# Transformer layer with rotary attention, gated linear recurrence and routed experts

A Trainium2 kernel in raw Bass, and a series of changes to it. Each change is traced through the code, then its result is given.

The kernel takes two sequences through normalisation and an input projection, then a convolution with a gated recurrence beside rotary attention, an output projection, and an expert feed-forward whose outputs are scatter-added into `y`. Each engine has one in-order program; the Python lists `steps` and `attn` give the compute engines the same order of stages. Operands are split into a high part (scalar copy to `F32R`) and a low rest (vector or Pool subtraction), and `product` accumulates three matmuls in PSUM. In the expert phase weight rows pass through `SPLIT = 6` slots of `e_hi` and `e_lo`, numbered 24 per expert, while `row_hi`, `row_lo` and `row_used` count rows copied, subtracted and consumed. Tensors sit at fixed SBUF offsets, so explicit semaphores alone order engines and DMAs.

## The inputs

The reference program's inputs, by name, type and shape:

~~~text
x_prompt: float32 [1, 512, 1024]
x_sample: float32 [1, 512, 1024]
norm1_g: float32 [1, 1024]
w_in: float32 [1, 1024, 1792]
q_norm_g: float32 [1, 64]
k_norm_g: float32 [1, 64]
conv_w: float32 [1, 4, 512]
conv_b: float32 [1, 512]
lru_w_r: float32 [1, 2, 8, 64, 64]
lru_b_r: float32 [1, 2, 512]
lru_w_i: float32 [1, 2, 8, 64, 64]
lru_b_i: float32 [1, 2, 512]
lru_lambda: float32 [1, 2, 512]
w_out: float32 [1, 1024, 1024]
norm2_g: float32 [1, 1024]
router_w: float32 [1, 1024, 16]
exp_w_gate: float32 [1, 16, 1024, 1024]
exp_w_up: float32 [1, 16, 1024, 1024]
exp_w_down: float32 [1, 16, 1024, 1024]
~~~

## The kernel

This version passes the check below. Parts that the changes do not touch are left out, as marked.

~~~python
from contextlib import ExitStack
import concourse.bass as bass
from concourse import mybir
F32 = mybir.dt.float32
F32R = mybir.dt.float32r
U32 = mybir.dt.uint32
ALU = mybir.AluOpType
ACT = mybir.ActivationFunctionType
AX_X = mybir.AxisListType.X
P = 128
SEQS = 2
GRID_W = 64
ROPE_THETA = 10000.0
EPS = 1e-6
LRU_C = 8.0
CONV_LEFT = 2
def layer_program(nc, x0, x1, norm1_g, w_in, q_norm_g, k_norm_g, conv_w, conv_b, lru_w_r, lru_b_r,
                  lru_w_i, lru_b_i, lru_lambda, w_out, norm2_g, router_w, w_gate, w_up, w_down,
                  rope_cos, rope_sin, y):
    S, D = x0.shape[1], x0.shape[2]
    T = SEQS * S
    NB = T // P
    BPS = S // P
    KC = D // P
    HD = q_norm_g.shape[1]
    LRU_W = lru_lambda.shape[2]
    CT = LRU_W // P
    ATTN_W = D - LRU_W
    HQ = ATTN_W // HD
    KV_W = (w_in.shape[2] - ATTN_W - 2 * LRU_W) // 2
    QKV = ATTN_W + 2 * KV_W
    TAPS = conv_w.shape[1]
    BD = lru_w_r.shape[3]
    KVH = KV_W // HD
    E = router_w.shape[2]
    CAP = 2 * S // E
    assert SEQS * CAP == P and HD * 2 == P
    h2_rows = nc.dram_tensor("h2_rows", (T, D), F32, kind="Internal").ap()
    GW = 256
    XR0, GATE0 = QKV, QKV + LRU_W
    GROUPS = [("xr", 0, XR0), ("xr", 2, XR0 + GW), ("qkv", 2 * GW, 2 * GW), ("qkv", 0, 0), ("qkv", GW, GW),
              ("gate", 0, GATE0), ("gate", 2, GATE0 + GW)]
    NG = len(GROUPS)
    GATE_G = NG - 2
    JOBS = 4
    ctx = ExitStack()
    sem = lambda name: ctx.enter_context(nc.semaphore(name))
    base = -(-nc.sbuf_base // 64) * 64
    K = 1024
    def at(name, offset, shape, dt):
        return nc.alloc_sbuf_tensor_at(name, shape, dt, offset=base + offset)
# ... lines 52 to 55 left out
    SM = 2560
# ... lines 57 to 62 left out
    V_CONVW, V_CONVB, V_BR, V_BI, V_LAM = 0, 16, 20, 28, 36
# ... lines 64 to 71 left out
    XP = S + TAPS - 1
# ... lines 73 to 93 left out
    VW = (2 * KVH + 1) * HD
    v_hi = at("v_hi", R1 + 80 * K, [P, NB, VW], F32R)
    v_lo = at("v_lo", R1 + 90 * K, [P, NB, VW], F32R)
    QK = ATTN_W + KV_W
    NH = HQ + KVH
# ... lines 99 to 103 left out
    PROB_SLOTS = 10
# ... lines 105 to 119 left out
    QUIET = R1 + 48 * K
# ... lines 121 to 128 left out
    mixL_lo = at("mixL_lo", SM, [P, CT, T], F32R)
    wo_at = [SM + 16 * K + 8 * K * k for k in range(3)] + [R1 + 102 * K + 8 * K * k for k in range(3)] + [
        R1 + 64 * K + 8 * K * k for k in range(2)]
    wo_hi = [at(f"wo_hi{k}", o, [P, D], F32R) for k, o in enumerate(wo_at)]
    wo_lo = [at(f"wo_lo{k}", o + 4 * K, [P, D], F32R) for k, o in enumerate(wo_at)]
    wo_raw = [at(f"wo_raw{k}", o + 4 * K, [P, D], F32) for k, o in enumerate(wo_at)]
    WO_EARLY = 6
    x_again = at("x_again", R1 + 80 * K, [P, D], F32)
    x2 = at("x2", R1 + 84 * K, [P, 2, D], F32)
    h2 = at("h2", R1 + 92 * K, [P, 2, D], F32)
    aff_work = at("aff_work", R1, [48, 2, S], F32)
    top_val = at("top_val", R1 + 4 * K, [48, CAP], F32)
    top_idx = at("top_idx", R1 + 4 * K + 256, [48, CAP], U32)
# ... lines 142 to 149 left out
    SPLIT = 6
# ... lines 151 to 163 left out
    bank = nc.alloc_psum_tensor("bank", [P, 8, 512], F32)
# ... lines 165 to 212 left out
    SEMS_OF = {"xr": xr_out, "gate": gate_out, "qkv": qkv_out}
    def evacuated(g, j):
        kind = GROUPS[g][0]
        before = sum(GROUPS[i][0] == kind for i in range(g))
        return SEMS_OF[kind], JOBS * before + j + 1
    steps = [("sum_squares", 0)]
    for b in range(NB + 1):
        steps.append(("normalise", b))
        if b == BPS - 2:
            steps.append(("split_w", 0))
        if b == BPS - 1:
            steps.append(("vectors",))
        if b in (BPS, BPS + 2):
            steps.append(("project", 0, (b - BPS) // 2))
    steps.append(("softplus",))
    LRU_AT = {}
    for ct in range(CT):
        c = 3 + 4 * ct
        for n, step in ((c + 1, ("gates", ct, 0)), (c + 2, ("gates", ct, 1)), (c + 3, ("decay", ct)),
                        (c + 3, ("conv", ct + 1)), (c + 4, ("scan", ct))):
# ... lines 233 to 235 left out
    PREPARE = ("square", "sum", "rstd", "turn", "norm", "hi", "lo")
    PREP_FROM = 4 + 4 * CT
# ... lines 238 to 251 left out
        if 2 <= i <= BPS + 1:
            LRU_AT.setdefault(n, []).append(("lo", i - 2))
    for n in range(NG * JOBS):
        g, j = divmod(n, JOBS)
        if n >= 2:
            steps.append(("project", g, j))
        first = [step for step in LRU_AT.get(n, []) if step[0] == "scan"]
        steps += first
        if n:
            steps.append(("empty", (n - 1) // JOBS, (n - 1) % JOBS))
        if j == 0 and g + 1 < NG:
            steps.append(("split_w", g + 1))
        steps += [step for step in LRU_AT.pop(n, []) if step not in first]
    steps.append(("empty", NG - 1, JOBS - 1))
    for n in sorted(LRU_AT):
        steps += LRU_AT[n]
    HEADS = SEQS * HQ
    UNITS = HEADS * BPS
    T_LAG, V_LAG = 6, 8
    USES = 3
    attn = [(stage, n) for n in range(USES * BPS) for stage in ("transpose", "out")]
    beside = {3: [("v", 0)]}
    SPLIT_FROM = 34
    for i in range(BPS):
        b = BPS + i
        first = 2 + 7 * i
        beside.setdefault(first, []).append(("hi", b))
        beside.setdefault(first + 1, []).append(("lo", b))
        for j in range(USES):
            beside.setdefault(first + 2 + 2 * j, []).append(("transpose", USES * b + j))
            beside.setdefault(first + 3 + 2 * j, []).append(("out", USES * b + j))
    for u in range(UNITS + V_LAG + 2):
        attn.append(("slot", u))
        attn += beside.get(u, [])
        for stage, late in (("split_hi", 0), ("split_lo", 2)):
            n = u - late - SPLIT_FROM
            if n % 2 == 0 and 0 <= n // 2 < 2 * WO_EARLY:
                attn.append((stage, n // 2))
            if n % 3 == 1 and 0 <= n // 3 < 2 * CT:
                attn.append((stage, 2 * WO_EARLY + n // 3))
        k = u - (UNITS + 2)
        if 0 <= k < WO_EARLY:
            attn.append(("project_out", k))
    def pair_set(b):
        return min(b, BPS)
    def prep_bank(n):
        return 4 + n % 4 if n < USES * BPS else 7
    def prep_free(n):
        return n - 3 if n < USES * BPS else n
    PAIRS_ONE_BANK = 3
    def out_bank(pair):
        return 6 if pair < PAIRS_ONE_BANK or pair % 2 == 0 else 7
    def pair_cols(head):
        kv = head % HQ // (HQ // KVH)
        first = 2 * HD * kv + (HD if head % 2 == 0 else 0)
        return slice(first, first + 2 * HD)
    def v_of(v):
        return v[:, :, HD:HD + 2 * HD * KVH].rearrange("p b (g w) -> p b g w", g=KVH)[:, :, :, 0:HD]
    def v_in(qkv):
        return qkv[:, :, QK:QKV].rearrange("p b (g w) -> p b g w", g=KVH)
    block = ctx.enter_context(nc.Block())
    @block.sync
    def _(sp):
        rows = [(0, conv_w[0].rearrange("t (c p) -> (t c) p", p=P)), (16, conv_b[0].rearrange("(c p) -> c p", p=P)),
                (20, lru_b_r[0].rearrange("d (c p) -> (d c) p", p=P)), (28, lru_b_i[0].rearrange("d (c p) -> (d c) p", p=P)),
                (36, lru_lambda[0].rearrange("d (c p) -> (d c) p", p=P))]
        def load_w(g):
            col = GROUPS[g][2]
            sp.dma_start(w_raw[:, :, :], w_in[0, :, col:col + GW].rearrange("(k p) n -> p k n", p=P)).then_inc(wraw_loaded, 16)
        for b in range(NB):
            src = (x0 if b < BPS else x1)[0, (b % BPS) * P:(b % BPS + 1) * P, :]
            sp.dma_start(x_nat[:, b, :], src).then_inc(x_loaded[b], 16)
            if b == 0:
                sp.dma_start(g1b[:, :], norm1_g[0:1, :].to_broadcast([P, D])).then_inc(g1_loaded, 16)
            if b == 1:
                for at_row, rows_in in rows:
                    sp.dma_start(vec_rows[at_row:at_row + rows_in.shape[0], :], rows_in).then_inc(vec_loaded, 16)
            if b == BPS - 2:
                load_w(0)
        for g in range(1, NG):
            sp.wait_ge(wlo_done, g)
            load_w(g)
        sp.wait_ge(xc_done, CT)
        sp.dma_start(cos_sin[:, 0, :, :], rope_cos.rearrange("(b p) d -> p b d", p=P)).then_inc(tabs_loaded, 16)
        sp.dma_start(cos_sin[:, 1, :, :], rope_sin.rearrange("(b p) d -> p b d", p=P)).then_inc(tabs_loaded, 16)
        for i, g in enumerate((q_norm_g, k_norm_g)):
            sp.dma_start(gains[:, 2 * i, :], g[0:1, :].to_broadcast([P, HD])).then_inc(tabs_loaded, 16)
        def load_wo(k):
            sp.dma_start(wo_raw[k][:, :], w_out[0, k * P:(k + 1) * P, :]).then_inc(wo_loaded[k], 16)
        sp.wait_ge(qk_lo_done, 2 * NB)
        sp.wait_ge(v_lo_done, 1)
        for k in range(3):
            load_wo(k)
        sp.wait_ge(qkT_done, USES * NB)
        for k in range(3, WO_EARLY):
            load_wo(k)
        sp.wait_ge(scores_done, UNITS)
        for k in range(WO_EARLY, KC):
            load_wo(k)
        sp.dma_start(g2b[:, :], norm2_g[0:1, :].to_broadcast([P, D])).then_inc(consts3_loaded, 16)
        sp.dma_start(router[:, :, :], router_w[0].rearrange("(k p) e -> p k e", p=P)).then_inc(consts3_loaded, 16)
        sp.wait_ge(pv_done, UNITS)
        def load(raw, i, w, e, loaded):
            sp.dma_start(raw[:, i, :, :], w[0, e, 2 * i * P:2 * (i + 1) * P, :].rearrange("(r p) n -> p r n", p=P)
                         if isinstance(e, int) else
                         w[0, bass.ds(e, 1), 2 * i * P:2 * (i + 1) * P, :].rearrange("o (r p) n -> p (o r) n", p=P)).then_inc(loaded[i], 16)
        for b in range(NB):
            if b:
                sp.wait_ge(x2_done, b)
            sp.dma_start(x_again[:, :], (x0 if b < BPS else x1)[0, (b % BPS) * P:(b % BPS + 1) * P, :]).then_inc(xa_loaded, 16)
            if b == 0:
                for i in range(4):
                    load(raw_gate, i, w_gate, 0, gate_loaded)
            if b:
                c = b - 1
                sp.dma_start(y[c * P:(c + 1) * P, :], x2[:, c % 2, :]).then_inc(x2_stored[c % 2], 16)
                sp.wait_ge(h2_done, c + 1)
                sp.dma_start(h2_rows[c * P:(c + 1) * P, :], h2[:, c % 2, :]).then_inc(h2_stored[c % 2], 16)
        sp.wait_ge(outproj_done, NB)
        for i in range(1, 4):
            load(raw_up, i, w_up, 0, up_loaded)
        for i in range(2):
            load(raw_down, i, w_down, 0, down_loaded)
        sp.wait_ge(x2_done, NB)
        sp.dma_start(y[(NB - 1) * P:NB * P, :], x2[:, (NB - 1) % 2, :]).then_inc(x2_stored[(NB - 1) % 2], 16)
        sp.wait_ge(h2_done, NB)
        sp.dma_start(h2_rows[(NB - 1) * P:NB * P, :], h2[:, (NB - 1) % 2, :]).then_inc(h2_stored[(NB - 1) % 2], 16)
        for i in range(2):
            sp.wait_ge(x2_stored[i], 16 * (NB // 2))
            sp.wait_ge(h2_stored[i], 16 * (NB // 2))
        sp.wait_ge(h2T_done, 2 * NB)
        load(raw_up, 0, w_up, 0, up_loaded)
        for i in range(2, 4):
            load(raw_down, i, w_down, 0, down_loaded)
        def step_loads(e, first=False):
            for i in range(4):
                if first and i == 2:
                    for p in range(2):
                        sp.wait_ge(xs_loaded[p], 16)
                sp.wait_ge(row_lo, e * 24 + (2 * i + 2))
                load(raw_gate, i, w_gate, e + 1, gate_loaded)
            for i in range(0 if first else 4):
                sp.wait_ge(row_lo, e * 24 + (8 + 2 * i + 2))
                load(raw_down, i, w_down, e, down_loaded)
            for i in range(4):
                sp.wait_ge(row_lo, e * 24 + (16 + 2 * i + 2))
                load(raw_up, i, w_up, e + 1, up_loaded)
        step_loads(0, True)
        with sp.Fori(1, E - 1) as e:
            step_loads(e)
        for i in range(4):
            sp.wait_ge(row_lo, (E - 1) * 24 + 8 + 2 * i + 2)
            load(raw_down, i, w_down, E - 1, down_loaded)
    @block.gpsimd
    def _(pool):
        pool.memset(ident[:, :], 0.0).then_inc(ident_zeroed, 1)
        pool.memset(eps, EPS).then_inc(pool_ready, 1)
        pool.memset(bd_raw[:, :, :], 0.0).then_inc(pool_ready, 1)
        pool.memset(xr_pad[:, :, :, 0:CONV_LEFT], 0.0).then_inc(pool_ready, 1)
        pool.memset(xr_pad[:, :, :, CONV_LEFT + S:XP], 0.0).then_inc(pool_ready, 1)
        pool.wait_ge(ident_zeroed, 1)
        pool.affine_select(out=ident[:, :], in_=ident[:, :], compare_op=ALU.not_equal, fill=1.0, base=0,
                           pattern=[[-1, P]], channel_multiplier=1).then_inc(pool_ready, 1)
        pool.wait_ge(tabs_loaded, 4 * 16)
        quarter = HD // 4
# ... lines 417 to 429 left out
        for step in steps:
            kind, arg = step[0], step[1:]
            if kind == "turn":
                b, = arg
                if b == 0:
                    pool.wait_ge(qkv_out, 3 * JOBS)
                    pool.wait_ge(gates_done, 2 * CT)
                if b == 1:
                    pool.wait_ge(scan_done, CT)
                if b >= 2:
                    pool.wait_ge(qk_norm_done, b - 1)
# ... lines 441 to 453 left out
        for kind, n in attn:
# ... lines 455 to 458 left out
            elif kind == "slot" and 0 <= n - 1 < UNITS:
                u = n - 1
                pool.wait_ge(recip_done, u + 1)
                pool.tensor_scalar(prob[:, u % PROB_SLOTS, :], prob[:, u % PROB_SLOTS, :], row_stat[:, 2, u:u + 1], 1.0,
                                   ALU.mult, ALU.mult).then_inc(prob_done, 1)
        pool.wait_ge(scores_done, UNITS)
        pool.memset(aff_pad[:, :, :], 0.0).then_inc(pad_zeroed, 1)
        pool.wait_ge(outproj_done, NB)
        for j in range(SPLIT):
            pool.wait_ge(row_hi, j + 1)
            pool.tensor_tensor(e_lo[:, j, :], raw_gate[:, j // 2, j % 2, :], e_hi[:, j, :].bitcast(F32), ALU.subtract).then_inc(row_lo, 1)
        pool.wait_ge(routed, 2)
        for i in range(2):
            pool.wait_ge(h2_stored[i], 16 * (NB // 2))
            pool.wait_ge(x2_stored[i], 16 * (NB // 2))
        for e in range(4):
# ... lines 475 to 479 left out
            pool.sem_inc(gather_ready, 1)
            pool.indirect_dma_start(xs[:, p, :], None, h2_rows, bass.IndirectOffsetOnAxis(ap=idx_now[:, p:p + 1], axis=0)).then_inc(xs_loaded[p], 16)
        def scatter_step(e, copied):
            pool.tensor_copy(idx_now[:, 2:3], idx_all[:, bass.ds(e, 1)] if not isinstance(e, int) else idx_all[:, e:e + 1]).then_inc(idx_copied, 1)
            pool.wait_ge(idx_copied, copied)
            pool.wait_ge(ys_done, e + 2)
            pool.sem_inc(scatter_ready, 1)
            pool.indirect_dma_start(y, bass.IndirectOffsetOnAxis(ap=idx_now[:, 2:3], axis=0), ys[:, :], None, compute_op=ALU.add).then_inc(scattered, 16)
            pool.wait_ge(scattered, e * 16 + 16)
            pool.sem_inc(ys_free, 1)
        pool.sem_inc(ys_free, 1)
        with pool.Fori(0, (E - 4) // 2) as pair:
            e = pair * 2
            for parity in range(2):
# ... lines 494 to 497 left out
                pool.indirect_dma_start(xs[:, parity, :], None, h2_rows,
                                        bass.IndirectOffsetOnAxis(ap=idx_now[:, parity:parity + 1], axis=0)).then_inc(xs_loaded[parity], 16)
                scatter_step(e + parity, e * 2 + (6 + 2 * parity))
        for e in range(E - 4, E):
            scatter_step(e, 4 + 2 * (E - 4) + e - (E - 4) + 1)
    @block.scalar
    def _(act):
        def load_bd(ct):
            for d in range(2):
                for m, w in enumerate((lru_w_r, lru_w_i)):
                    for n in range(P // BD):
                        act.dma_start(bd_raw[n * BD:(n + 1) * BD, 2 * d + m, n * BD:(n + 1) * BD],
                                      w[0, d, ct * (P // BD) + n, :, :]).then_inc(bd_loaded, 16)
        def prepare(kind, n=0):
            if kind == "square":
                if n == 0:
                    act.wait_ge(qkv_out, 3 * JOBS)
                    act.wait_ge(gates_done, 2 * CT)
                if n >= 2:
                    act.wait_ge(qk_sum_done, n - 1)
                act.activation(qk_sq[:, n % 2, :], qkv[:, n, 0:QK], ACT.Square).then_inc(qk_sq_done, 1)
            elif kind == "rstd":
                act.wait_ge(qk_sum_done, NB)
                act.activation(qk_stat[:, 2, :], qk_stat[:, 0, :], ACT.Sqrt, scale=1.0 / HD, bias=eps).then_inc(qk_root_done, 1)
            elif kind == "hi":
                i = pair_set(n)
                act.wait_ge(qk_norm_done, n + 1)
                if n > BPS:
                    act.wait_ge(qkT_done, USES * n)
                act.activation(q_pair[i][:, :, 0, :].bitcast(F32R), qkv[:, n, 0:ATTN_W].rearrange("p (h d) -> p h d", h=HQ), ACT.Copy)
                for copy in range(2):
                    ins = act.activation(k_pair[i][:, :, 0, copy, :].bitcast(F32R),
                                         qkv[:, n, ATTN_W:QK].rearrange("p (h d) -> p h d", h=KVH), ACT.Copy)
                ins.then_inc(qk_hi_done, 1)
        act.wait_ge(pool_ready, 1)
        act.activation(small[:, 122:123], eps, ACT.Sqrt)
        for step in steps:
            kind, arg = step[0], step[1:]
            if kind in ("sum_squares", "normalise"):
                b = arg[0] + (kind == "normalise")
                if b < NB:
                    act.wait_ge(x_loaded[b], 16)
                    act.activation(junk[:, :], x_nat[:, b, :], ACT.Square, accum_out=sumsq1[:, b:b + 1]).then_inc(sumsq_ready, 1)
                    act.wait_ge(sumsq_ready, b + 1)
                    act.activation(root1[:, b:b + 1], sumsq1[:, b:b + 1], ACT.Sqrt, scale=1.0 / D, bias=eps).then_inc(root_ready, 1)
                if b >= 2:
                    b -= 2
                    for h in range(2):
                        act.wait_ge(xt_done, 2 * b + h + 1)
                        act.activation(hT_hi[:, 4 * h:4 * h + 4, b * P:(b + 1) * P],
                                       bank[:, 4 + 2 * (b % 2) + h, :].rearrange("p (k t) -> p k t", k=4), ACT.Copy).then_inc(ht_hi_done, 1)
            elif kind == "split_w":
                g, = arg
                act.wait_ge(wraw_loaded, 16 * (g + 1))
                if g >= 2:
                    act.wait_ge(proj_done, JOBS * (g - 1))
                act.activation(w_hi[:, g % 2, :, :], w_raw[:, :, :], ACT.Copy).then_inc(whi_done, 1)
            elif kind == "vectors":
                act.wait_ge(pool_ready, 5)
                load_bd(0)
            elif kind == "softplus":
                act.wait_ge(sp_abs_done, 1)
                act.activation(sp_exp, sp_abs, ACT.Exp, scale=-1.0).then_inc(sp_exp_done, 1)
            elif kind == "empty":
                g, j = arg
                what, c0, _ = GROUPS[g]
                if what == "gate":
                    n = JOBS * (g - GATE_G) + j
                    act.wait_ge(scan_done, CT)
                    if n >= 2:
                        act.wait_ge(gated, n - 1)
# ... lines 569 to 574 left out
            elif kind == "conv":
                ct, = arg
                act.wait_ge(bd_loaded, 8 * 16 * (ct + 1))
                if ct:
                    act.wait_ge(gates_done, 2 * ct)
                act.activation(bd_hi[:, :, :], bd_raw[:, :, :], ACT.Copy).then_inc(bd_hi_done, 1)
                act.wait_ge(xc_done, ct + 1)
                act.activation(xc_hi[:, :], xc[:, :], ACT.Copy).then_inc(xc_hi_done, 1)
                if ct + 1 < CT:
                    act.wait_ge(bd_lo_done, ct + 1)
                    load_bd(ct + 1)
            elif kind == "gates":
                ct, d = arg
                act.wait_ge(gates_done, 2 * ct + d + 1)
                if ct:
                    act.wait_ge(mult2_done, 2 * (ct - 1) + d + 1)
                act.activation(rt[d][:, :], bank[:, 4:6, :].rearrange("p a b -> p (a b)"), ACT.Sigmoid,
                               bias=vecs[:, V_BR + CT * d + ct:V_BR + CT * d + ct + 1]).then_inc(sigm_done, 1)
                if ct:
                    act.wait_ge(scan_done, ct)
                act.activation(ib[d][:, :], bank[:, 6:8, :].rearrange("p a b -> p (a b)"), ACT.Sigmoid,
                               bias=vecs[:, V_BI + CT * d + ct:V_BI + CT * d + ct + 1]).then_inc(sigm_done, 1)
            elif kind == "decay":
                ct, = arg
# ... lines 599 to 607 left out
            elif kind == "scan":
                ct, = arg
                for d in range(2):
                    act.wait_ge(mult2_done, 2 * ct + d + 1)
                    act.activation(mult[d][:, :], mult[d][:, :], ACT.Sqrt).then_inc(root_done, 1)
            elif kind in PREPARE:
                prepare(kind, *arg)
        def split_wo_hi(k, half):
            cols = slice(half * D // 2, (half + 1) * D // 2)
            act.wait_ge(wo_loaded[k], 16)
            act.activation(wo_hi[k][:, cols], wo_raw[k][:, cols], ACT.Copy).then_inc(wo_hi_done, 1)
        act.wait_ge(scan_done, CT)
        for kind, n in attn:
            if kind == "hi":
# ... lines 622 to 639 left out
            elif kind == "slot":
# ... lines 641 to 652 left out
                if u < UNITS:
                    if u == 0:
                        act.wait_ge(gated, SEQS * CT)
                    act.wait_ge(max_done, u + 1)
                    if u >= PROB_SLOTS:
# ... lines 658 to 663 left out
        for b in range(NB + 1):
            if b < NB:
# ... lines 666 to 672 left out
                act.wait_ge(sumsq2_done, b + 1)
                act.activation(root1[:, b:b + 1], sumsq1[:, b:b + 1], ACT.Sqrt, scale=1.0 / D, bias=eps).then_inc(root2_done, 1)
            if b:
                c = b - 1
# ... lines 677 to 679 left out
                        act.wait_ge(logits_done, c - 1)
                    act.activation(h2T[:, c % 2, 4 * h:4 * h + 4, :], bank[:, 4 + h, :].rearrange("p (k t) -> p k t", k=4),
                                   ACT.Copy).then_inc(h2T_out, 1)
        act.wait_ge(aff_shifted, 1)
        act.activation(aff_e[:, :, :], aff_e[:, :, :], ACT.Exp).then_inc(aff_exp_done, 1)
        def hi_row(first, m, raw, loaded, value, j, inc=1):
            row = first + (8 * m + j)
            act.wait_ge(loaded[j // 2], value)
            if isinstance(row, int) and 16 <= row < 19:
                act.wait_ge(row_used, row - 11)
            elif not (isinstance(row, int) and row < SPLIT):
                act.wait_ge(row_used, first + (8 * m + j - SPLIT + 1) if 8 * m + j - SPLIT + 1 >= 0 else first - (SPLIT - 1 - 8 * m - j))
            act.activation(e_hi[:, (8 * m + j) % SPLIT, :], raw[:, j // 2, j % 2, :], ACT.Copy).then_inc(row_hi, inc)
        def turn_hi(out, done, count, out_done):
            for h in range(2):
                act.wait_ge(done, count + (h + 1))
                act.activation(out[:, 4 * h:4 * h + 4, :], bank[:, 6 + h, :].rearrange("p (k t) -> p k t", k=4), ACT.Copy).then_inc(out_done, 1)
        def silu_of(e, used):
            act.wait_ge(row_used, used)
            act.activation(silu[:, :], bank[:, 0:2, :].rearrange("p a b -> p (a b)"), ACT.Silu).then_inc(silu_done, 1)
        def results(e):
            act.wait_ge(ys_free, e + 1)
            act.activation(ys[:, :], bank[:, 4:6, :].rearrange("p a b -> p (a b)"), ACT.Copy,
                           scale=gate_all[:, e:e + 1] if isinstance(e, int) else gate_all[:, bass.ds(e, 1)]).then_inc(ys_done, 1)
        def step_hi(e, parity):
            n = (e + 1) * 24
            for j in range(8):
                hi_row(n, 0, raw_gate, gate_loaded, (e + 2) * 16, j)
            turn_hi(hidT_hi, hidT_done, e * 2, hidT_hi_done)
            for j in range(8):
                hi_row(n, 1, raw_down, down_loaded, (e + 1) * 16, j)
                if j == 5:
                    act.wait_ge(hid_done, e + 1)
                    silu_of(e + 1, n + 8)
            return n
        act.sem_inc(ys_done, 1)
        act.wait_ge(outproj_done, NB)
        for j in range(SPLIT):
            hi_row(0, 0, raw_gate, gate_loaded, 16, j)
# ... lines 719 to 726 left out
        def step_act(e, parity, more):
            n = step_hi(e, parity)
            if more:
                turn_hi(xsT_hi[:, parity, :, :], xsT_done, (e + 2) * 2, xsT_hi_done)
            for j in range(8):
                hi_row(n, 2, raw_up, up_loaded, (e + 2) * 16, j)
                if j == 5:
                    act.wait_ge(row_used, n + 16)
                    results(e)
        with act.Fori(0, (E - 2) // 2) as pair:
            e = pair * 2
            step_act(e, 0, True)
            step_act(e + 1, 1, True)
        step_act(E - 2, 0, False)
        for j in range(2):
            hi_row(24 * E, 0, raw_down, down_loaded, 16 * E, j)
        turn_hi(hidT_hi, hidT_done, 2 * (E - 1), hidT_hi_done)
        for j in range(2, 8):
            hi_row(24 * E, 0, raw_down, down_loaded, 16 * E, j)
        act.wait_ge(row_used, 24 * E + 8)
        results(E - 1)
    @block.tensor
    def _(pe):
        def product(out, l_hi, l_lo, r_hi, r_lo, first, last):
            pe.matmul(out, l_hi, r_hi, start=first, stop=False)
            pe.matmul(out, l_hi, r_lo, start=False, stop=False)
            return pe.matmul(out, l_lo, r_hi, start=False, stop=last)
        pe.wait_ge(pool_ready, 5)
        for step in steps:
            kind, arg = step[0], step[1:]
            if kind == "normalise":
# ... lines 758 to 761 left out
                if b >= 2:
                    pe.wait_ge(ht_lo_done, 2 * (b - 1))
                for h in range(2):
                    for k in range(4):
# ... lines 766 to 772 left out
            elif kind == "project":
                g, j = arg
                what, c0, _ = GROUPS[g]
                if g == 0 and j % 2 == 0:
                    pe.wait_ge(ht_lo_done, BPS * (j + 2))
                if j == 0:
                    pe.wait_ge(wlo_done, g + 1)
# ... lines 780 to 807 left out
        def transposes(out_bank, pieces, done):
            for i, piece in enumerate(pieces):
                ins = pe.transpose(bank[:, out_bank, i * P:(i + 1) * P], piece, ident[:, :])
            ins.then_inc(done, 1)
# ... lines 812 to 901 left out
        def rows(first, m, first_bank, l_hi, l_lo, between, inc_last=1):
            for j in range(8):
                if j in between:
                    between[j]()
                pe.wait_ge(row_lo, first + (8 * m + j + 1))
                slot = (8 * m + j) % SPLIT
                for h in range(2):
                    cols = slice(h * 512, (h + 1) * 512)
                    ins = product(bank[:, first_bank + h, :], l_hi[:, j, :], l_lo[:, j, :], e_hi[:, slot, cols], e_lo[:, slot, cols],
                                  j == 0, j == 7)
                ins.then_inc(row_used, inc_last if j == 7 else 1)
        def turn_tokens(loaded, parity):
            pe.wait_ge(xs_loaded[parity], loaded)
            for h in range(2):
                transposes(6 + h, [xs[:, parity, (4 * h + i) * P:(4 * h + i + 1) * P] for i in range(4)], xsT_done)
        def turn_hidden(e):
            pe.wait_ge(hid_done, e + 1)
            for h in range(2):
                transposes(6 + h, [hid[:, (4 * h + i) * P:(4 * h + i + 1) * P] for i in range(4)], hidT_done)
# ... lines 921 to 923 left out
        def tokens_1():
            turn_tokens(16, 1)
# ... lines 926 to 930 left out
            def hidden():
                pe.wait_ge(xsT_lo_done, e * 2 + 4)
                turn_hidden(e)
            def tokens():
                turn_tokens(tokens_at(e, parity), parity)
# ... lines 936 to 942 left out
        def tokens_at(e, parity):
            return (e - parity) * 8 + 32
        with pe.Fori(0, (E - 2) // 2) as pair:
            e = pair * 2
            step_pe(e, 0, True)
            step_pe(e + 1, 1, True)
        step_pe(E - 2, 0, False)
        turn_hidden(E - 1)
        pe.wait_ge(hidT_lo_done, 2 * E)
        pe.wait_ge(ys_done, E)
        rows(24 * E, 0, 4, hidT_hi, hidT_lo, {})
    @block.vector
    def _(dve):
        own = [0]
        def link(ins):
            own[0] += 1
            ins.then_inc(dve_step, 1)
            dve.wait_ge(dve_step, own[0])
        def newton(rstd, mean_sq, tmp):
            link(dve.tensor_tensor(tmp, rstd, rstd, ALU.mult))
            link(dve.tensor_tensor(tmp, tmp, mean_sq, ALU.mult))
            link(dve.tensor_scalar(tmp, tmp, -0.5, 1.5, ALU.mult, ALU.add))
            return dve.tensor_tensor(rstd, rstd, tmp, ALU.mult)
        def prepare(kind, n=0):
            quarter = HD // 4
            if kind == "sum":
                dve.wait_ge(qk_sq_done, n + 1)
                dve.tensor_reduce(qk_stat[:, 0, n * NH:(n + 1) * NH], qk_sq[:, n % 2, :].rearrange("p (h d) -> p h d", h=NH),
                                  AX_X, ALU.add).then_inc(qk_sum_done, 1)
            elif kind == "rstd":
                dve.wait_ge(qk_sum_done, NB)
                dve.tensor_scalar(qk_stat[:, 1, :], qk_stat[:, 0, :], 1.0 / HD, EPS, ALU.mult, ALU.add)
                dve.wait_ge(qk_root_done, 1)
                link(dve.reciprocal(qk_stat[:, 3, :], qk_stat[:, 2, :]))
                newton(qk_stat[:, 3, :], qk_stat[:, 1, :], qk_stat[:, 2, :]).then_inc(qk_rstd_done, 1)
            elif kind == "turn":
                b = n
                if b == 0:
                    dve.wait_ge(tabs_done, 13)
                    dve.wait_ge(gates_done, 2 * CT)
                for i, (c0, h) in enumerate(((0, HQ), (ATTN_W, KVH))):
                    for a in range(2):
                        src = qkv[:, b, c0:c0 + h * HD].rearrange("p (h a o d) -> p h a o d", h=h, a=2, o=2)[:, :, a, ::-1, :]
                        out = swapped[b % 2][:, c0:c0 + h * HD].rearrange("p (h a o d) -> p h a o d", h=h, a=2, o=2)[:, :, a, :, :]
                        sin = tab[:, 2 * i + 1, b % BPS:b % BPS + 1, a * 2 * quarter:(a + 1) * 2 * quarter].rearrange(
                            "p b (o d) -> p b o d", o=2).to_broadcast([P, h, 2, quarter])
                        ins = dve.tensor_tensor(out, src, sin, ALU.mult)
                ins.then_inc(swapped_done, 1)
            elif kind == "norm":
                b = n
                dve.wait_ge(turned_done, 2 * (b + 1))
                dve.wait_ge(swapped_done, b + 1)
                link(dve.tensor_tensor(turned[b % 2][:, :], turned[b % 2][:, :], swapped[b % 2][:, :], ALU.add))
                dve.wait_ge(qk_rstd_done, 1)
                dve.tensor_tensor(qkv[:, b, 0:QK].rearrange("p (h d) -> p h d", h=NH), turned[b % 2][:, :].rearrange("p (h d) -> p h d", h=NH),
                                  qk_stat[:, 3, b * NH:(b + 1) * NH].unsqueeze(2).to_broadcast([P, NH, HD]),
                                  ALU.mult).then_inc(qk_norm_done, 1)
            elif kind == "lo":
                b, i = n, pair_set(n)
                qn = qkv[:, b, 0:QK].rearrange("p (h d) -> p h d", h=NH)
                dve.wait_ge(qk_norm_done, b + 1)
                dve.wait_ge(qk_hi_done, b + 1)
                dve.tensor_tensor(q_pair[i][:, :, 1, :].bitcast(F32R), qn[:, 0:HQ, :], q_pair[i][:, :, 0, :], ALU.subtract).then_inc(qk_lo_done, 1)
                for copy in range(2):
                    ins = dve.tensor_tensor(k_pair[i][:, :, 1, copy, :].bitcast(F32R), qn[:, HQ:NH, :], k_pair[i][:, :, 0, 0, :], ALU.subtract)
                ins.then_inc(qk_lo_done, 1)
        dve.wait_ge(g1_loaded, 16)
        for step in steps:
            kind, arg = step[0], step[1:]
            if kind == "normalise":
                b, = arg
                if b < NB:
                    dve.wait_ge(root_ready, b + 1)
                    dve.reciprocal(rstd1[:, b:b + 1], root1[:, b:b + 1]).then_inc(rstd_ready, 1)
                    dve.wait_ge(rstd_ready, b + 1)
                    if b >= 2:
                        dve.wait_ge(xt_done, 2 * (b - 1))
                    dve.scalar_tensor_tensor(out=x_norm[:, b % 2, :], in0=x_nat[:, b, :], scalar=rstd1[:, b:b + 1],
                                             in1=g1b[:, :], op0=ALU.mult, op1=ALU.mult).then_inc(xn_ready, 1)
                if b:
                    b -= 1
                    for h in range(2):
                        dve.wait_ge(ht_hi_done, 2 * b + h + 1)
                        out = hT_lo[:, 4 * h:4 * h + 4, b * P:(b + 1) * P]
                        dve.tensor_tensor(out, bank[:, 4 + 2 * (b % 2) + h, :].rearrange("p (k t) -> p k t", k=4),
                                          hT_hi[:, 4 * h:4 * h + 4, b * P:(b + 1) * P].bitcast(F32),
                                          ALU.subtract).then_inc(ht_lo_done, 1)
            elif kind == "split_w":
                g, = arg
                dve.wait_ge(whi_done, g + 1)
                dve.tensor_tensor(w_lo[:, g % 2, :, :], w_raw[:, :, :], w_hi[:, g % 2, :, :].bitcast(F32),
                                  ALU.subtract).then_inc(wlo_done, 1)
            elif kind == "vectors":
                dve.wait_ge(vec_t, 1)
# ... lines 1037 to 1102 left out
        def split_wo_lo(k, half):
            cols = slice(half * D // 2, (half + 1) * D // 2)
            dve.wait_ge(wo_hi_done, 2 * k + half + 1)
            dve.tensor_tensor(wo_lo[k][:, cols], wo_raw[k][:, cols], wo_hi[k][:, cols].bitcast(F32), ALU.subtract).then_inc(wo_lo_done, 1)
# ... lines 1107 to 1183 left out
        dve.tensor_copy(gate_all[:, :], bank[:, 5, E:2 * E]).then_inc(routed, 1)
        def lo_row(first, m, raw, j, inc=1):
            slot = (8 * m + j) % SPLIT
            dve.wait_ge(row_hi, first + (8 * m + j + 1))
            dve.tensor_tensor(e_lo[:, slot, :], raw[:, j // 2, j % 2, :], e_hi[:, slot, :].bitcast(F32), ALU.subtract).then_inc(row_lo, inc)
        def turn_lo(out, hi, hi_done, count, done):
            for h in range(2):
                dve.wait_ge(hi_done, count + (h + 1))
                dve.tensor_tensor(out[:, 4 * h:4 * h + 4, :], bank[:, 6 + h, :].rearrange("p (k t) -> p k t", k=4),
                                  hi[:, 4 * h:4 * h + 4, :].bitcast(F32), ALU.subtract).then_inc(done, 1)
        def hidden(e):
            dve.wait_ge(row_used, e * 24 + 24)
            dve.wait_ge(silu_done, e + 1)
            dve.tensor_tensor(hid[:, :], bank[:, 2:4, :].rearrange("p a b -> p (a b)"), silu[:, :], ALU.mult).then_inc(hid_done, 1)
        turn_lo(xsT_lo[:, 0, :, :], xsT_hi[:, 0, :, :], xsT_hi_done, 0, xsT_lo_done)
        dve.wait_ge(row_lo, SPLIT)
        for j in range(SPLIT, 8):
            lo_row(0, 0, raw_gate, j, 9 if j == 7 else 1)
# ... lines 1202 to 1204 left out
        def step_dve(e, parity, more):
            n = (e + 1) * 24
            for j in range(8):
                lo_row(n, 0, raw_gate, j)
                if j == 3:
                    hidden(e)
            turn_lo(hidT_lo, hidT_hi, hidT_hi_done, e * 2, hidT_lo_done)
            for j in range(8):
                lo_row(n, 1, raw_down, j)
            if more:
                turn_lo(xsT_lo[:, parity, :, :], xsT_hi[:, parity, :, :], xsT_hi_done, (e + 2) * 2, xsT_lo_done)
            for j in range(8):
                lo_row(n, 2, raw_up, j)
        with dve.Fori(0, (E - 2) // 2) as pair:
            e = pair * 2
            step_dve(e, 0, True)
            step_dve(e + 1, 1, True)
        step_dve(E - 2, 0, False)
        for j in range(2):
            lo_row(24 * E, 0, raw_down, j)
        hidden(E - 1)
        turn_lo(hidT_lo, hidT_hi, hidT_hi_done, 2 * (E - 1), hidT_lo_done)
        for j in range(2, 8):
            lo_row(24 * E, 0, raw_down, j)
    ctx.close()
_INS = ["x_prompt", "x_sample", "norm1_g", "w_in", "q_norm_g", "k_norm_g", "conv_w", "conv_b", "lru_w_r", "lru_b_r",
        "lru_w_i", "lru_b_i", "lru_lambda", "w_out", "norm2_g", "router_w", "exp_w_gate", "exp_w_up", "exp_w_down"]
def rope_tables(S, head_dim):
    import numpy as np
    pos = np.arange(S)
    axis_dim = head_dim // 2
    inv_freq = (np.float32(ROPE_THETA) ** (-np.arange(0, axis_dim, 2, dtype=np.float32) / np.float32(axis_dim))).astype(np.float32)
    row = (pos // GRID_W).astype(np.float32)[:, None] * inv_freq
    col = (pos % GRID_W).astype(np.float32)[:, None] * inv_freq
    cos = np.concatenate([np.cos(row), np.cos(row), np.cos(col), np.cos(col)], axis=1).astype(np.float32)
    sin = np.concatenate([-np.sin(row), np.sin(row), -np.sin(col), np.sin(col)], axis=1).astype(np.float32)
    return cos, sin
def kernel(**inputs):
# ... lines 1243 to 1247 left out
    S, D = inputs["x_prompt"].shape[1:]
    cos, sin = rope_tables(S, inputs["q_norm_g"].shape[1])
    given = {name: np.ascontiguousarray(inputs[name]) for name in _INS} | {"rope_cos": cos, "rope_sin": sin}
    for name, a in given.items():
        arrays[f"in_{name}_dram"] = a
        args.append(nc.dram_tensor(f"in_{name}_dram", a.shape, mybir.dt.from_np(a.dtype), kind="ExternalInput").ap())
    args.append(nc.dram_tensor("y_dram", (SEQS * S, D), F32, kind="ExternalOutput").ap())
# ... lines 1255 to 1258 left out
~~~

## The check

Each version is built for the chip and then run in the instruction-level simulator with its race detector on. The run must end, and the outputs must be finite and agree with the reference within bounds. A version can fail by a data race (a PSUM bank conflict among them), a semaphore race, a deadlock, NaN or inf, wrong values, a read of memory that it has not written, or a refusal by the build. The simulator fills memory that was never written with NaN and refuses most reads of bytes that still belong to an earlier tile.

## Change 1, to the kernel above

~~~diff
--- before.py
+++ after.py
@@ -255,13 +255,11 @@
         g, j = divmod(n, JOBS)
         if n >= 2:
             steps.append(("project", g, j))
-        first = [step for step in LRU_AT.get(n, []) if step[0] == "scan"]
-        steps += first
         if n:
             steps.append(("empty", (n - 1) // JOBS, (n - 1) % JOBS))
         if j == 0 and g + 1 < NG:
             steps.append(("split_w", g + 1))
-        steps += [step for step in LRU_AT.pop(n, []) if step not in first]
+        steps += LRU_AT.pop(n, [])
     steps.append(("empty", NG - 1, JOBS - 1))
     for n in sorted(LRU_AT):
         steps += LRU_AT[n]
@@ -376,6 +374,7 @@
         sp.dma_start(y[(NB - 1) * P:NB * P, :], x2[:, (NB - 1) % 2, :]).then_inc(x2_stored[(NB - 1) % 2], 16)
         sp.wait_ge(h2_done, NB)
         sp.dma_start(h2_rows[(NB - 1) * P:NB * P, :], h2[:, (NB - 1) % 2, :]).then_inc(h2_stored[(NB - 1) % 2], 16)
+        sp.wait_ge(outproj_done, NB)
         for i in range(2):
             sp.wait_ge(x2_stored[i], 16 * (NB // 2))
             sp.wait_ge(h2_stored[i], 16 * (NB // 2))
@@ -385,9 +384,6 @@
             load(raw_down, i, w_down, 0, down_loaded)
         def step_loads(e, first=False):
             for i in range(4):
-                if first and i == 2:
-                    for p in range(2):
-                        sp.wait_ge(xs_loaded[p], 16)
                 sp.wait_ge(row_lo, e * 24 + (2 * i + 2))
                 load(raw_gate, i, w_gate, e + 1, gate_loaded)
             for i in range(0 if first else 4):
@@ -396,6 +392,8 @@
             for i in range(4):
                 sp.wait_ge(row_lo, e * 24 + (16 + 2 * i + 2))
                 load(raw_up, i, w_up, e + 1, up_loaded)
+        for p in range(2):
+            sp.wait_ge(xs_loaded[p], 16)
         step_loads(0, True)
         with sp.Fori(1, E - 1) as e:
             step_loads(e)
@@ -530,7 +528,6 @@
                                          qkv[:, n, ATTN_W:QK].rearrange("p (h d) -> p h d", h=KVH), ACT.Copy)
                 ins.then_inc(qk_hi_done, 1)
         act.wait_ge(pool_ready, 1)
-        act.activation(small[:, 122:123], eps, ACT.Sqrt)
         for step in steps:
             kind, arg = step[0], step[1:]
             if kind in ("sum_squares", "normalise"):
@@ -685,9 +682,7 @@
         def hi_row(first, m, raw, loaded, value, j, inc=1):
             row = first + (8 * m + j)
             act.wait_ge(loaded[j // 2], value)
-            if isinstance(row, int) and 16 <= row < 19:
-                act.wait_ge(row_used, row - 11)
-            elif not (isinstance(row, int) and row < SPLIT):
+            if not (isinstance(row, int) and row < SPLIT):
                 act.wait_ge(row_used, first + (8 * m + j - SPLIT + 1) if 8 * m + j - SPLIT + 1 >= 0 else first - (SPLIT - 1 - 8 * m - j))
             act.activation(e_hi[:, (8 * m + j) % SPLIT, :], raw[:, j // 2, j % 2, :], ACT.Copy).then_inc(row_hi, inc)
         def turn_hi(out, done, count, out_done):
~~~

The change puts `scan` after `empty`, moves the `xs_loaded` waits ahead of `step_loads`, repeats an `outproj_done` wait, and drops a `Sqrt` activation and a `hi_row` branch. Two things are to be checked: whether rows 16 to 18 wait on a `row_used` value that is reached and frees their `e_hi` slots, and whether the `xs` gathers can finish before any load in `step_loads` is issued.

The dropped branch asked `row - 11`, so 5, 6 and 7 for rows 16 to 18; the general line asks 11, 12 and 13. Their `e_hi` slots are 4, 5 and 0, last held by rows 4, 5 and 6, which are used at counts 5, 6 and 7. The larger counts cover them, since the Trainium skill's TensorE page has MATMULs complete in program order. Row 19 waits for 14, unchanged by the diff. Rows 0 to 7 and 16 to 18 counted singly give only 11, so `inc_last` of `rows` must add the missing counts at row 7, as `9 if j == 7 else 1` does for `row_lo`, which takes the count to 16. Row 7's own copy waits for 2, so 13 is reached.

The `xs_loaded` waits now precede `step_loads(0, True)`, whose loads bring expert 1's weights. Expert 0's gate pieces are issued at `b == 0`, and its up and down pieces ahead of these waits. The Pool gathers follow `outproj_done`, `row_hi` up to 6, `routed`, and stores already issued by the sync queue. Nothing ahead of them takes a byte from `step_loads`. The last `scan`, at n = 19, still stands ahead of the first gate `empty`, at n = 21, which waits for `scan_done` CT.

Verdict: it passes the check.

Result: the version passed the check.

## Change 2, on top of change 1

~~~diff
--- before.py
+++ after.py
@@ -374,7 +374,6 @@
         sp.dma_start(y[(NB - 1) * P:NB * P, :], x2[:, (NB - 1) % 2, :]).then_inc(x2_stored[(NB - 1) % 2], 16)
         sp.wait_ge(h2_done, NB)
         sp.dma_start(h2_rows[(NB - 1) * P:NB * P, :], h2[:, (NB - 1) % 2, :]).then_inc(h2_stored[(NB - 1) % 2], 16)
-        sp.wait_ge(outproj_done, NB)
         for i in range(2):
             sp.wait_ge(x2_stored[i], 16 * (NB // 2))
             sp.wait_ge(h2_stored[i], 16 * (NB // 2))
@@ -1220,7 +1219,7 @@
         hidden(E - 1)
         turn_lo(hidT_lo, hidT_hi, hidT_hi_done, 2 * (E - 1), hidT_lo_done)
         for j in range(2, 8):
-            lo_row(24 * E, 0, raw_down, j)
+            lo_row(24 * E - 8, 1, raw_down, j)
     ctx.close()
 _INS = ["x_prompt", "x_sample", "norm1_g", "w_in", "q_norm_g", "k_norm_g", "conv_w", "conv_b", "lru_w_r", "lru_b_r",
         "lru_w_i", "lru_b_i", "lru_lambda", "w_out", "norm2_g", "router_w", "exp_w_gate", "exp_w_up", "exp_w_down"]
~~~

The change removes the second `outproj_done` wait on the sync queue and gives the vector engine's last six `lo_row` calls a different base and `m`. Two things are to be checked: whether those calls use the `e_hi` and `e_lo` slots that `hi_row` fills and `rows` reads, and whether the remaining `outproj_done` wait still precedes every load that depends on it.

`lo_row` takes `slot = (8 * m + j) % SPLIT`. With m = 1, j = 2 to 7 gives slots 4, 5, 0, 1, 2, 3. The scalar engine's `hi_row(24 * E, 0, raw_down, down_loaded, 16 * E, j)` fills 2, 3, 4, 5, 0, 1, and `rows(24 * E, 0, 4, hidT_hi, hidT_lo, {})` reads those. The `row_hi` count asked is still 24E + j + 1.

At j = 2 the vector engine waits for 24E + 3, which covers the scalar copy into slot 2, and then reads `e_hi` slot 4. Slot 4 is written by the scalar row j = 4, the one that brings `row_hi` to 24E + 5. Besides its `down_loaded` piece, that row waits for `row_used` 24E - 1, which `hidden(E - 1)` has already required as 24E. Nothing orders the write against the read.

A second fault follows: PE reads `e_lo` slot 2, never refilled for this row. It waits for `row_lo` 24E + 3, raised by that same vector instruction, so the race comes first. The remaining `outproj_done` wait, for NB, still precedes the `raw_up` loads.

Verdict: it fails with a data race.

Result: the version failed with a data race.

~~~text
RaceCondition: Single-core race (core 0)
READ(e_hi_156) without proper synchronization with prior op WRITE(e_hi_156) which is Activation instruction #875, but this READ is only synchronized with Activation instructions through #873.
Prior Instruction I-2188 : ACT Activation wait:S[row_used]>=383 out=[dt.float32r@e_hi_156_set+4096:[[6144, 128], [1, 1024]]] in=[dt.float32@raw_down_154_set+4096:[[8192, 128], [1, 1024]], 0, 1, 0] func=ActivationFunctionType.Copy  update:S[row_hi]++1
Current Instruction I-7476 : DVE TensorTensor wait:S[row_hi]>=387 out=[dt.float32r@e_lo_157_set+4096:[[6144, 128], [1, 1024]]] in=[dt.float32@raw_down_154_set+2048:[[8192, 128], [1, 1024]], dt.float32@e_hi_156_set+4096:[[6144, 128], [1, 1024]]] op=AluOpType.subtract  update:S[row_lo]++1
  Fi
~~~

## Change 3, to the kernel above

~~~diff
--- before.py
+++ after.py
@@ -367,21 +367,18 @@
                 sp.dma_start(y[c * P:(c + 1) * P, :], x2[:, c % 2, :]).then_inc(x2_stored[c % 2], 16)
                 sp.wait_ge(h2_done, c + 1)
                 sp.dma_start(h2_rows[c * P:(c + 1) * P, :], h2[:, c % 2, :]).then_inc(h2_stored[c % 2], 16)
-        sp.wait_ge(outproj_done, NB)
-        for i in range(1, 4):
-            load(raw_up, i, w_up, 0, up_loaded)
-        for i in range(2):
-            load(raw_down, i, w_down, 0, down_loaded)
         sp.wait_ge(x2_done, NB)
         sp.dma_start(y[(NB - 1) * P:NB * P, :], x2[:, (NB - 1) % 2, :]).then_inc(x2_stored[(NB - 1) % 2], 16)
         sp.wait_ge(h2_done, NB)
         sp.dma_start(h2_rows[(NB - 1) * P:NB * P, :], h2[:, (NB - 1) % 2, :]).then_inc(h2_stored[(NB - 1) % 2], 16)
+        sp.wait_ge(outproj_done, NB)
         for i in range(2):
             sp.wait_ge(x2_stored[i], 16 * (NB // 2))
             sp.wait_ge(h2_stored[i], 16 * (NB // 2))
         sp.wait_ge(h2T_done, 2 * NB)
-        load(raw_up, 0, w_up, 0, up_loaded)
-        for i in range(2, 4):
+        for i in range(4):
+            load(raw_up, i, w_up, 0, up_loaded)
+        for i in range(4):
             load(raw_down, i, w_down, 0, down_loaded)
         def step_loads(e, first=False):
             for i in range(4):
@@ -530,7 +527,6 @@
                                          qkv[:, n, ATTN_W:QK].rearrange("p (h d) -> p h d", h=KVH), ACT.Copy)
                 ins.then_inc(qk_hi_done, 1)
         act.wait_ge(pool_ready, 1)
-        act.activation(small[:, 122:123], eps, ACT.Sqrt)
         for step in steps:
             kind, arg = step[0], step[1:]
             if kind in ("sum_squares", "normalise"):
~~~

The change issues all first-expert `raw_up` and `raw_down` loads after `h2T_done`, moves the `outproj_done` wait later, and drops an early `Sqrt` activation. Two things are to be checked: whether every wait now ahead of those loads can be met without `up_loaded` or `down_loaded`, and whether each `raw_up` and `raw_down` piece is still loaded once, with the count `hi_row` expects.

The loads now stand behind `x2_done`, `h2_done` and `outproj_done` at NB, the stores' counts of 16 * (NB // 2), and `h2T_done` at 2 * NB. In the printed code `up_loaded` and `down_loaded` are waited on only through `act.wait_ge(loaded[j // 2], value)` in `hi_row`. The scalar engine's first `hi_row` calls come after its loop `for b in range(NB + 1)`, which copies both `h2T` halves of all NB blocks, and they name `raw_gate`, loaded at `b == 0`. The Pool's six `e_lo` subtractions also read `raw_gate`. The stores counted are issued earlier on this same queue. Every wait can therefore be met without the moved loads.

Pieces 1 to 3 of `raw_up` and 0 to 1 of `raw_down` lose their early load, and both later loops become `range(4)`, so each piece is issued once and its semaphore rises to 16. `hi_row` asks (e + 2) * 16 for expert e + 1's up rows and (e + 1) * 16 for expert e's down rows, so 16 is expert 0's count. `range(0 if first else 4)` still skips expert 0's down pieces, and `raw_up` reloads wait for `row_lo` 18 and above.

Verdict: it passes the check.

Result: the version passed the check.

## Change 4, on top of change 1

~~~diff
--- before.py
+++ after.py
@@ -374,7 +374,6 @@
         sp.dma_start(y[(NB - 1) * P:NB * P, :], x2[:, (NB - 1) % 2, :]).then_inc(x2_stored[(NB - 1) % 2], 16)
         sp.wait_ge(h2_done, NB)
         sp.dma_start(h2_rows[(NB - 1) * P:NB * P, :], h2[:, (NB - 1) % 2, :]).then_inc(h2_stored[(NB - 1) % 2], 16)
-        sp.wait_ge(outproj_done, NB)
         for i in range(2):
             sp.wait_ge(x2_stored[i], 16 * (NB // 2))
             sp.wait_ge(h2_stored[i], 16 * (NB // 2))
@@ -1216,7 +1215,7 @@
             step_dve(e + 1, 1, True)
         step_dve(E - 2, 0, False)
         for j in range(2):
-            lo_row(24 * E, 0, raw_down, j)
+            lo_row(24 * E - 8, 1, raw_down, j)
         hidden(E - 1)
         turn_lo(hidT_lo, hidT_hi, hidT_hi_done, 2 * (E - 1), hidT_lo_done)
         for j in range(2, 8):
~~~

The change removes the second `outproj_done` wait on the sync queue and gives the vector engine's first two final `lo_row` calls a different base and `m`. Two things are to be checked: whether those two calls use the `e_hi` and `e_lo` slots that `hi_row` fills and `rows` reads, and whether the remaining `outproj_done` wait precedes every load that depends on it.

`lo_row(24 * E - 8, 1, raw_down, j)` for j = 0 and 1 takes slots (8 + j) % 6 = 2 and 3, while `hi_row(24 * E, 0, ...)` fills 0 and 1 and `rows(24 * E, 0, ...)` reads 0 and 1. `e_lo` slot 2 was last filled for row 24E - 4, the `raw_up` row with m = 2 and j = 4, and PE is done with it at `row_used` 24E - 3.

The vector call at j = 0 waits only for `row_hi` 24E + 1. The scalar copy behind that count waits for `row_used` 24E - 5, which covers rows through 24E - 6. The vector queue's own wait for 24E stands in `hidden(E - 1)`, after these two calls. So the subtraction can overwrite `e_lo` slot 2 while PE's matmuls of row 24E - 4 still read it.

A second fault is that PE would multiply rows 24E and 24E + 1 by old rests in slots 0 and 1. PE reaches them only after `row_lo` 24E + 1, which this vector instruction raises, so the overwrite is met first. The remaining `outproj_done` wait still precedes the `raw_up` and `raw_down` loads.

Verdict: it fails with a data race.

Result: the version failed with a data race.

~~~text
RaceCondition: Single-core race (core 0)
WRITE(e_lo_157) without proper synchronization with prior op READ(e_lo_157) which is PE instruction #4793, but this WRITE is only synchronized with PE instructions through #4785.
Prior Instruction I-5942 :  PE Matmult out=[dt.float32@bank_set+1024:[[4096, 128], [1, 512]]] in=[dt.float32r@e_lo_157_set+2048:[[6144, 128], [1, 512]], dt.float32r@xsT_hi_159_set+1536:[[2048, 128], [1, 128]]] start_tensor_calc=False stop_tensor_calc=False tile_size=(128, 128) tile_position=(0, 0) 
Current Instruction I-7465 : DVE TensorTensor wait:S[row_hi]>=385 out=[dt.float32r@e_lo_157_set+2048:[[6144, 128], [1, 1024]]] in=[dt.float32@raw_down_154_set:[[8192, 128], [1, 1024]], dt.float32@e_hi_156_set+2048:[[6144, 128], [1, 1024]]] op=AluOpType.subtract  update:S[row_lo]++1
~~~
